# A change to a kernel

A Trainium2 kernel in Tile. Each change is traced through the code before it is run; then its result is given, and at the end why.

## The inputs

From the reference program:

~~~python
D_MODEL = 1024
BATCH = 1
SEQ = 256
DEPTH = 2
N_MIXERS = 2
N_SB_LAYERS = (DEPTH + 1) // 2
N_MLA_LAYERS = DEPTH // 2
Q_BLOCK = 128
EPS = 1e-6
SB_HEADS = 16
SB_HEAD_DIM = D_MODEL // SB_HEADS
MLA_HEADS = 16
MLA_Q_LORA = 256
MLA_KV_LORA = 128
MLA_NOPE_DIM = 64
MLA_ROPE_DIM = 32
MLA_V_DIM = 64
ROPE_THETA = 10000.0
D_FF = 2816
FFN_RESIDUAL_WEIGHT = 0.5
N_NORMS_PER_LAYER = 6
N_A_LAYERS = DEPTH // 2
N_B_LAYERS = DEPTH - N_A_LAYERS
PLE_DIM = 256
NORM_EPS = 1e-6
GATED_NORM_EPS = 1e-5
SSM_EXPAND = 2
D_INNER = SSM_EXPAND * D_MODEL
SSM_HEADDIM = 64
SSM_HEADS = D_INNER // SSM_HEADDIM
SSM_GROUPS = 8
SSM_HPG = SSM_HEADS // SSM_GROUPS
SSM_STATE = 128
CONV_K = 4
CONV_DIM = D_INNER + 2 * SSM_GROUPS * SSM_STATE
D_IN_PROJ = D_INNER + CONV_DIM + SSM_HEADS
SSD_CHUNK = 128
HEAD_DIM = 64
N_Q_HEADS = D_MODEL // HEAD_DIM
N_KV_HEADS = 2
Q_PER_KV = N_Q_HEADS // N_KV_HEADS
WINDOW = 128
ROT_DIM = HEAD_DIM // 4
ROPE_THETA_2 = 500000.0
PEER_HEADS = 8
N_KEYS = 128
def setup_inputs(seed=0):
    out = dict(first_inputs(seed))
    for name, value in second_inputs(seed + 1).items():
        if name != "x":
            out[name + "_2"] = value
    return out
def setup_inputs(seed=0):
    import zlib
    import numpy as np
    out = dict(_drawn_inputs(seed))
    spreads = {}
    factors = {'ssm_conv_b_2': 3.175,
     'ssm_D_2': 2.99,
     'kv_norm_2': 5.363,
     'kv_b_2': 5.688,
     'attn_norm_2': 8.0,
     'q_b_2': 8.0,
     'sinks_2': 8.0,
     'o_b_2': 15.421,
     'ple_norm_2': 6.93}
    for name, (base, spread) in spreads.items():
        noise = np.random.default_rng([zlib.crc32(name.encode()), seed]).standard_normal(out[name].shape)
        drawn = base * np.exp(spread * noise) if base else spread * noise
        out[name] = __import__('jax').numpy.asarray(drawn.astype(out[name].dtype))
    for name, factor in factors.items():
        out[name] = (out[name] * factor).astype(out[name].dtype)
    return out
~~~

## The kernel

This version passes the check below. Parts that the changes do not touch are left out, as marked.

~~~python
import math
from contextlib import ExitStack
import numpy as np
import concourse.bass as bass
import concourse.tile as tile
from concourse import mybir
from concourse._compat import with_exitstack
F32 = mybir.dt.float32
F32R = mybir.dt.float32r
BF16 = mybir.dt.bfloat16
F16 = mybir.dt.float16
I32 = mybir.dt.int32
U32 = mybir.dt.uint32
AF = mybir.ActivationFunctionType
ALU = mybir.AluOpType
AX = mybir.AxisListType
PSUM = bass.MemoryType.PSUM
P = 128
D = 1024
KD = D // P
T = 2
S = 256
NEG = -1.0e30
VERY_NEG = -3.0e38
DFF = 2816
NCH = DFF // 256
NHB = DFF // P
GC = {}
# ... lines 29 to 36 left out
NGC = _n
ROWS = {}
# ... lines 39 to 46 left out
NROW = _n
STAIR = [16 // (a + 1) for a in range(16)]
STAIR_OFF = [sum(STAIR[:a]) for a in range(16)]
NCAND = sum(STAIR)
VFROM = 30
UTICK = 1.3
EMP = 0
EM = lambda nc, h: nc.gpsimd if EMP & 1 << h % 2 else nc.vector
MEET = lambda nc: nc.gpsimd
GW = 2.6
LO0 = 24
LO1 = 72
LOS = 2
CW = 1.0
HS0 = 1
FF = 3
MAN0 = 4
MANE = {mybir.EngineType.DVE}
ELAG = 1
HOT = "gaga"
GSCALE = 2.0 ** 15
HEAD = 4
TLAG = 1
SBLEAD = 1
MLAPOOL = (7, 8)
AHEAD = 4
OLAG = 2
SSM_ORDER = (8, 9, 10, 11, 4, 5, 6, 7, 2, 3)
LEAD = 7
LATE = 6
MLAG = 1
NLAG = 2
LENT = 4
NOT_LENDING = ("mamba", "peer0", "peer1", "final")
VAHEAD = 8
RAW = 4
CONV = 3
NA = 4
NB = 4
GA = 1
REGION = {mybir.EngineType.PE, mybir.EngineType.Activation, mybir.EngineType.DVE,
          mybir.EngineType.Pool}
class Unit:
    def __init__(self, ap, kb, cols):
        self.ap, self.kb, self.cols, self.n = ap, kb, cols, kb * cols
        self.eng = None
        self.hi = self.lo = None
class Stream:
    RAW = RAW
    CONV = CONV
# ... lines 97 to 110 left out
    def enter(self):
        self.phase += 1
        self.extra, self.lent = None, 0
    def lend(self, pool, n):
        self.extra, self.lent = pool, n
    def lend_ahead(self, places):
        self.ahead = places, self.phase + 1
    def dma(self, upto):
        while self.d < min(upto, len(self.units)):
            u = self.units[self.d]
            raw = self.k.sp.tile([P, 1024], F32, tag="raw", bufs=self.RAW, name="raw")
            self.k.nc.sync.dma_start(raw[:, : u.n], u.ap)
            self.raw[self.d] = raw
            self.d += 1
    def place(self, u):
# ... lines 126 to 133 left out
        for way in ways:
# ... lines 135 to 138 left out
            if len(live) < bufs:
                live.append(self.c)
                return pool, bufs
        return None
    def conv(self, upto):
        nc = self.k.nc
        while self.c < min(upto, len(self.units)):
# ... lines 146 to 152 left out
            if isinstance(pool, list):
                hi, lo = pool[0]
                pool.append(pool.pop(0))
            else:
                hi = pool.tile([P, 1024], F32R, tag="whi", bufs=bufs, name="whi")
                lo = pool.tile([P, 1024], F32R, tag="wlo", bufs=bufs, name="wlo")
# ... lines 159 to 164 left out
            self.c += 1
    def take(self, n=1, conv=True):
        self.i += self.held
        self.held = n
        self.conv(self.i + n + (AHEAD if conv else 0))
        assert self.c >= self.i + n
        return self.units[self.i : self.i + n]
class HT:
    def __init__(self, hi, lo, r=None):
        self.hi, self.lo, self.r = hi, lo, r
    def blk(self, k, sl):
        return self.hi[:, k, sl], self.lo[:, k, sl]
class HTs:
    def __init__(self, parts):
        self.parts = parts
    def blk(self, k, sl):
        return self.parts[k // 8].blk(k % 8, sl)
class Next:
    def __init__(self, k, gname, where="ht", late=False):
        pool = k.hp if where == "ht" else k.kvp if where == "at" else where
        where = where if where in ("ht", "at") else "hs"
        self.late = late
        self.k, self.gname = k, gname
        self.both = pool.tile([P, 2, KD, S], F32R, tag=where, name=where)
        self.hi, self.lo = self.both[:, 0], self.both[:, 1]
        rm = k.sm.tile([P, 2, T], F32, tag="r", bufs=3, name="r")
        self.r, self.ms = rm[:, 0, :], rm[:, 1, :]
        self.src = [k.x[:, t, :] for t in range(T)]
    def blk(self, k, sl):
        return self.hi[:, k, sl], self.lo[:, k, sl]
    def trans(self, t):
        k = self.k
        self.trs = [k.tr(), k.tr()]
        for b in (0, 1, 4, 5, 2, 3, 6, 7):
            k.nc.tensor.transpose(
                self.at(b), self.src[t][:, b * P : (b + 1) * P], k.ident
            )
    def at(self, b):
        j = b // 4 * 2 + b % 2
        return self.trs[b // 2 % 2][:, j * P : (j + 1) * P]
    def splits(self, t, pairs=range(4)):
        sl = slice(t * P, (t + 1) * P)
        for pr in pairs:
            for b in (2 * pr, 2 * pr + 1):
                self.k.nc.scalar.activation(self.hi[:, b, sl], self.at(b), AF.Copy,
                                            scale=self.k.gcol(self.gname, b))
            for b in (2 * pr, 2 * pr + 1):
                self.k.nc.vector.scalar_tensor_tensor(
                    self.lo[:, b, sl], self.at(b), self.k.gcol(self.gname, b),
                    self.hi[:, b, sl].bitcast(F32), ALU.mult, ALU.subtract)
    def stats(self, t, pool):
        ts = slice(t, t + 1)
        self.k.rstd(self.r[:, ts], self.k.sumsq_x(t, pool), D, 1e-6, ms=self.ms[:, ts])
class Kern:
    def __init__(self, ctx, tc, aps):
        self.ctx, self.tc, self.nc, self.a = ctx, tc, tc.nc, aps
        nc = self.nc
        self.cp = ctx.enter_context(tc.tile_pool(name="const", bufs=1))
        self.sp = ctx.enter_context(tc.tile_pool(name="stream", bufs=1))
        self.hp = ctx.enter_context(tc.tile_pool(name="ht", bufs=1))
        self.sm = ctx.enter_context(tc.tile_pool(name="small", bufs=2))
        self.ps = ctx.enter_context(tc.tile_pool(name="acc", bufs=3, space=PSUM))
        self.pt = ctx.enter_context(tc.tile_pool(name="tr", bufs=2, space=PSUM))
        self.nm = 0
        self.bg = None
        self.credit = 0.0
        self.last_act = None
        self.nx = self.region = self.spec = self.spec_next = self.kvp = None
    def consts(self):
        nc, cp = self.nc, self.cp
        self.x = cp.tile([P, T, D], F32, name="x")
        for t in range(T):
            nc.scalar.dma_start(self.x[:, t, :], self.a["x"][t * P : (t + 1) * P, :])
        self.gc = cp.tile([P, NGC], F32, name="gc")
        nc.scalar.dma_start(self.gc, self.a["gcols"])
        self.ident = cp.tile([P, P], F32, name="ident")
        nc.gpsimd.memset(self.ident, 0.0)
        nc.gpsimd.affine_select(
            out=self.ident, in_=self.ident, compare_op=ALU.not_equal, fill=1.0,
            base=0, pattern=[[-1, P]], channel_multiplier=1,
        )
        self.identb = cp.tile([P, P], BF16, name="identb")
        nc.gpsimd.tensor_copy(self.identb, self.ident)
        self.mhalf = cp.tile([P, 16], F32, name="mhalf")
        nc.gpsimd.memset(self.mhalf, -0.5)
    def tri(self, pool, name, dtype, n, keep, other, base, step, mult):
        t = pool.tile([P, n], dtype, name=name)
        self.nc.gpsimd.memset(t, keep)
        self.nc.gpsimd.affine_select(
            out=t, in_=t, compare_op=ALU.is_ge, fill=other, base=base,
            pattern=[[step, n]], channel_multiplier=mult,
        )
        return t
    def row(self, pool, name, tag=None, bufs=1):
        off, w = ROWS[name]
        t = pool.tile([P, w], F32, tag=tag or ("row_" + name), bufs=bufs, name="row_" + name)
        self.nc.scalar.dma_start(t, self.a["rows"][0:1, off : off + w].broadcast_to([P, w]))
        return t
    def gcol(self, name, i=0):
        c = GC[name] + i
        return self.gc[:, c : c + 1]
    def mm3(self, out, lh, ll, rh, rl, start, stop):
        mm = self.nc.tensor.matmul
        mm(out, lh, rh, start=start, stop=False, skip_group_check=True)
        mm(out, lh, rl, start=False, stop=False, skip_group_check=True)
        mm(out, ll, rh, start=False, stop=stop, skip_group_check=True)
    def split(self, src, shape, tag, pool, bufs=1):
        hi = pool.tile(shape, F32R, tag=tag + "h", bufs=bufs, name=tag + "h")
        lo = pool.tile(shape, F32R, tag=tag + "l", bufs=bufs, name=tag + "l")
        self.split_into(hi, lo, src)
        return hi, lo
    def split_into(self, hi, lo, src, gain=None):
        nc = self.nc
        if gain is None:
            nc.scalar.copy(hi, src)
            nc.vector.tensor_tensor(lo, src, hi.bitcast(F32), ALU.subtract)
        else:
            nc.scalar.activation(hi, src, AF.Copy, scale=gain)
            nc.vector.scalar_tensor_tensor(
                lo, src, gain, hi.bitcast(F32), ALU.mult, ALU.subtract
            )
    def rstd(self, out, ss, n, eps, mul=1.0, ms=None):
        w = 1.0 / (mul * mul)
        g = self.nc.gpsimd
        ms = out if ms is None else ms
        g.tensor_scalar(ms, ss, w / n, w * eps, ALU.mult, ALU.add)
        g.tensor_tensor(out, ms, self.mhalf[:, : out.shape[1]], ALU.pow)
    def junk(self, pool):
        if isinstance(pool, bass.AP):
            return pool
        return pool.tile([P, D], BF16, tag="junk", bufs=1, name="junk")
    def sumsq_x(self, t, pool):
        s1 = self.sm.tile([P, 1], F32, tag="s1", bufs=4, name="s1")
        self.nc.scalar.activation(self.junk(pool), self.x[:, t, :], AF.Square, accum_out=s1)
        return s1
    def begin(self, pool):
        if self.nx is None:
            gname, where = self.spec
            self.nx = Next(self, gname, where or pool, where is None)
            if not self.nx.late:
                self.nx.trans(0)
                self.nx.splits(0)
                self.nx.stats(0, pool)
        nx, self.nx = self.nx, None
        return nx
    def tail_mid(self, t, left):
        if t == 1 and left == self.when and self.nx is not None:
            self.nx.trans(0)
    def tail_step(self, t, sq, fin, pool=None):
        if t == 0:
# ... lines 315 to 318 left out
            if self.spec_next is not None and self.spec_next[1] is not None:
                self.nx = Next(self, *self.spec_next)
                self.when = 0 if self.s.held < 3 else 1
            return
        nx = self.nx
        self.tail_mid(1, 0)
        if nx is not None:
            nx.splits(0, range(3))
        sq(1)
        for h in range(2):
            fin(1, h)
        if nx is not None:
            nx.splits(0, range(3, 4))
            nx.stats(0, pool)
    def open_region(self):
        self.region = ExitStack()
        self.region.enter_context(self.tc.manual_schedule(engines=REGION))
    def close_region(self):
        if self.region is not None:
            self.region.close()
            self.region = None
    def second(self, nx, pool):
        if nx.late:
            return
        nx.trans(1)
        nx.splits(1)
    def head_done(self, nx, pool):
        nx.stats(1, pool)
        self.s.conv(self.s.i + self.s.held + AHEAD)
        self.close_region()
    def head_units(self):
        return HEAD if self.s.lent >= 4 else 3
    def tick(self, budget=1.0):
        self.credit = min(self.credit + budget, budget) if self.bg is None else self.credit + budget
        while self.bg is not None and self.credit > 0:
            try:
                self.credit -= next(self.bg) or 1.0
            except StopIteration:
                self.bg = None
                self.credit = 0.0
    def drain_bg(self):
        while self.bg is not None:
            self.tick()
        self.credit = 0.0
    def chunk_n(self, acc, ht, units, kb0, nk, t, cols):
        k = kb0
        for u in units:
            for kk in range(u.kb):
                sl = slice(t * P, (t + 1) * P)
                self.mm3(
                    acc[:, t, :cols], ht.hi[:, k, sl], ht.lo[:, k, sl],
                    u.hi[:, kk, :], u.lo[:, kk, :], k == 0, k == nk - 1,
                )
                k += 1
    def nat(self, acc, ht, cols, head=None, mid=None, tick=0):
        i = 0
        while i < 4:
            at_head = head is not None and i == 0
            n = self.head_units() if at_head else 1
            us = self.s.take(n, conv=not at_head)
            for t in range(T):
                for j, u in enumerate(us):
                    if at_head and t == 0 and j == n - 1:
                        self.second(ht, head)
                    self.chunk_n(acc, ht, [u], 2 * (i + j), KD, t, cols)
            if at_head:
                self.head_done(ht, head)
            i += n
            self.tick(tick * n)
            if mid is not None and i in mid:
                mid[i]()
    def wide(self, accs, ht, nk, head=None, mid=None, tail=None):
        k = 0
        while k < nk:
            at_head = head is not None and k == 0
            end = min(max(self.s.lent, 3), 4)
            at_tail = tail is not None and k == nk - end
            n = end if at_tail else self.head_units() if at_head else 1
            us = self.s.take(n, conv=not at_head)
            if at_tail:
                assert self.bg is None
                self.open_region()
            for t in range(T):
                for j, u in enumerate(us):
                    if at_head and t == 0 and j == n - 1:
                        self.second(ht, head)
                    if at_tail:
                        self.tail_mid(t, n - j)
                    for h in range(2):
                        sl = slice(t * P, (t + 1) * P)
                        hs = slice(h * 512, (h + 1) * 512)
                        self.mm3(
                            accs[t][:, h, :], *ht.blk(k + j, sl),
                            u.hi[:, 0, hs], u.lo[:, 0, hs], k + j == 0, k + j == nk - 1,
                        )
                if at_tail:
                    self.tail_step(t, *tail)
            if at_head:
                self.head_done(ht, head)
            k += n
            if mid is not None and k in mid:
                mid[k]()
            self.tick(n)
    def chunk_t(self, acc, ht, nk, kb0, units):
        k = kb0
        for u in units:
            for kk in range(u.kb):
                for b in range(u.cols // P):
                    self.mm3t(acc[:, b // 2, (b % 2) * S : (b % 2 + 1) * S], u, kk, b, ht, k, nk)
                k += 1
    def mm3t(self, out, u, kk, b, ht, k, nk):
        mm = self.nc.tensor.matmul
        wh, wl = u.hi[:, kk, b * P : (b + 1) * P], u.lo[:, kk, b * P : (b + 1) * P]
        first, last = k == 0 and b % 2 == 0, k == nk - 1
        mm(out, wh, ht.hi[:, k, :], start=first, stop=False, skip_group_check=True)
        mm(out, wh, ht.lo[:, k, :], start=False, stop=False, skip_group_check=True)
        mm(out, wl, ht.hi[:, k, :], start=False, stop=last, skip_group_check=True)
    def log_exp_table(self):
        with ExitStack() as es:
            if self.last_act is not None:
                es.enter_context(self.tc.issue_after(self.last_act))
            self.nc.scalar.preload_act_table_set("natural_log_exp_and_others")
            return self.traced()
    def traced(self):
        return self.nc.cur_bb.bb.instructions[-1]
    def acc(self):
        return self.ps.tile([P, 2, 512], F32, tag="acc", name="acc")
    def tr(self):
        return self.pt.tile([P, 512], F32, tag="tr", name="tr")
    def post_norm(self, accs, grow, pool, mul):
        nc = self.nc
        r, tmp = {}, {}
        def sq(t):
            s1 = self.sm.tile([P, 1], F32, tag="s1", bufs=4, name="s1")
            nc.scalar.activation(
                self.junk(pool).rearrange("p (h c) -> p h c", h=2), accs[t], AF.Square, accum_out=s1
            )
            r[t] = self.sm.tile([P, 1], F32, tag="rp", bufs=4, name="rp")
            self.rstd(r[t], s1, D, 1e-6, mul)
            for h in range(2):
                hs = slice(h * 512, (h + 1) * 512)
                tmp[t, h] = pool.tile([P, 512], F32, tag="ptmp", bufs=3, name="ptmp")
                nc.vector.tensor_tensor(tmp[t, h], accs[t][:, h, :], grow[:, hs], ALU.mult)
        def fin(t, h):
            xt = self.x[:, t, h * 512 : (h + 1) * 512]
            nc.vector.scalar_tensor_tensor(xt, tmp[t, h], r[t], xt, ALU.mult, ALU.add)
        return sq, fin, pool
    def add_x(self, accs, pool):
        def fin(t, h):
            xt = self.x[:, t, h * 512 : (h + 1) * 512]
            self.nc.vector.tensor_tensor(xt, xt, accs[t][:, h, :], ALU.add)
        return (lambda t: None), fin, pool
    def chunk_units(self, name, n, cols=512, kb=2):
        a = self.a[name]
        return [Unit(a[i], kb, cols) for i in range(n)]
    def wide_units(self, ap, nk):
        return [Unit(ap[k * P : (k + 1) * P, :], 1, 1024) for k in range(nk)]
    def ffn_units(self, l, w):
        a = self.a["ffn_in"]
        u = [Unit(a[l, w, i], 2, 512) for i in range(NCH * 4)]
        return u + self.wide_units(self.a["ffn_out"][l, w], NHB)
    def ffn(self, l, w):
        nc = self.nc
        with self.tc.tile_pool(name=f"ffn{l}{w}", bufs=1, reuse_waits="tile") as p:
            ht = self.begin(p)
            hid = HT(
                p.tile([P, NHB, S], F32R, name="hidh"), p.tile([P, NHB, S], F32R, name="hidl")
            )
            pend = None
            def flush():
                nonlocal pend
                if pend is None:
                    return
                c, hs = pend
                pend = None
                tr = self.tr()
                for j in range(2):
                    for t in range(T):
                        nc.tensor.transpose(
                            tr[:, j * S + t * P : j * S + (t + 1) * P],
                            hs[t][:, j * P : (j + 1) * P], self.ident,
                        )
                sl = slice(2 * c, 2 * c + 2)
                self.split_into(
                    hid.hi[:, sl, :].rearrange("p a b -> p (a b)"),
                    hid.lo[:, sl, :].rearrange("p a b -> p (a b)"), tr,
                )
            for c in range(NCH):
                acc = self.acc()
                self.nat(acc, ht, 512, p if c == 0 else None, {2: flush})
                if c == 0:
                    grow = self.row(p, f"post{l}{w}")
                hs = []
                for t in range(T):
                    r = ht.r[:, t : t + 1]
                    sg = p.tile([P, 256], F32, tag="sg", bufs=4, name="sg")
                    nc.scalar.activation(sg, acc[:, t, 0:256], AF.Silu, scale=r)
                    self.last_act = self.traced()
                    hd = p.tile([P, 256], F32, tag="hd", bufs=4, name="hd")
                    nc.vector.scalar_tensor_tensor(
                        hd, acc[:, t, 256:512], r, sg, ALU.mult, ALU.mult
                    )
                    hs.append(hd)
                pend = (c, hs)
            accs = [self.acc(), self.acc()]
            self.wide(accs, hid, NHB, mid={3: flush}, tail=self.post_norm(accs, grow, p, 0.5))
    def ot_pair(self, ot, pr, V, A):
        nc = self.nc
        o = self.tr()
        for hh in range(2):
            h = 2 * pr + hh
            b = slice(64 * hh, 64 * hh + 64)
            Ah = A(h)
            nc.tensor.matmul(o[b, 0:256], V(0, h), Ah[:, 0:256], start=True, stop=False,
                             skip_group_check=True)
            nc.tensor.matmul(o[b, 128:256], V(1, h), Ah[:, 256:384], start=False, stop=True,
                             skip_group_check=True)
        self.split_into(ot.hi[:, pr, :], ot.lo[:, pr, :], o[:, 0:256])
    def sb_units(self):
        return self.wide_units(self.a["sb_v"], 8) + self.chunk_units("sb_qk", 16) + \
            self.wide_units(self.a["sb_out"], 8)
    def sb(self):
        nc = self.nc
        with self.tc.tile_pool(name=f"sb", bufs=1, reuse_waits="tile") as p:
            ht = self.begin(p)
            accs = [self.acc(), self.acc()]
            self.wide(accs, ht, KD, head=p)
            grow = self.row(p, "postm0")
            smask = self.tri(p, "smask", BF16, P, 0.0, NEG, -1, 1, -1)
            ones = p.tile([P, 2, P], F32, name="ones")
            nc.gpsimd.memset(ones, -1.0)
            nc.gpsimd.affine_select(
                out=ones[:, 0, :], in_=ones[:, 0, :], compare_op=ALU.is_ge, fill=0.0, base=0,
                pattern=[[-1, P]], channel_multiplier=1)
            minus = p.tile([P, 2, P], F32R, name="minus")
            nc.gpsimd.tensor_copy(minus, ones)
            nu, nones = minus[:, 0, :], minus[:, 1, :]
            qT = p.tile([P, 8, S], F32, name="qT")
            kT = p.tile([P, 8, S], F32, name="kT")
            V = p.tile([P, T, D], F32, name="V")
            ot = HT(p.tile([P, 8, S], F32R, name="oth"), p.tile([P, 8, S], F32R, name="otl"))
# ... lines 560 to 562 left out
            def logits(n):
                zz = self.acc()
                for hh in range(2):
                    b, z = slice(64 * hh, 64 * hh + 64), zz[:, hh, :]
                    mm(z[:, 0:256], kT[b, n, 0:128], qT[b, n, :], start=True, stop=False,
                       skip_group_check=True)
# ... lines 569 to 572 left out
                e = p.tile([P, 2, 384], F32, tag="sbe", bufs=2, name="sbe")
# ... lines 574 to 579 left out
            def weights(zz, sp):
# ... lines 581 to 588 left out
                A = p.tile([P, 2, 384], F32, tag="A", bufs=2, name="A")
# ... lines 590 to 592 left out
            def steps():
                zs, As = {}, {}
                for n in range(10):
                    if 0 <= n - 2:
                        A = As.pop(n - 2)
                        self.ot_pair(ot, n - 2, lambda t, h: V[:, t, h * 64 : (h + 1) * 64],
                                     lambda h: A[:, h % 2, :])
                    if n < 8:
                        zs[n] = logits(n)
# ... lines 602 to 611 left out
            for c in range(4):
                acc = self.acc()
                for i in range(4):
                    self.chunk_t(acc, ht, KD, 2 * i, self.s.take(1))
                    if c > 0 and i % 2 == 1:
                        next(gen)
# ... lines 618 to 621 left out
                nc.vector.tensor_tensor(
                    kT[:, 2 * c : 2 * c + 2, :], acc[:, 1, :].rearrange("p (a b) -> p a b", a=2),
                    rb2, ALU.mult)
            self.out_product(ot, gen, SBLEAD, lambda accs: self.post_norm(accs, grow, p, 1.0))
    def spread(self, pool, r):
        tr = self.tr()
        for t in range(T):
            self.nc.tensor.matmul(
                tr[:, t * P : (t + 1) * P], r[:, t : t + 1].broadcast_to([P, P]), self.ident,
                start=True, stop=True, skip_group_check=True)
        rb = pool.tile([P, S], F32, name="rb")
        self.nc.scalar.copy(rb, tr[:, 0:S])
        return rb
    def rope_table(self, p, pos_name, freq_name, n):
        nc = self.nc
        fr = self.row(p, freq_name)
        posi = p.tile([P, T], I32, name="posi")
        nc.scalar.dma_start(posi, self.a[pos_name])
        pos = p.tile([P, T], F32, name="pos")
        nc.vector.tensor_copy(pos, posi)
        ang = p.tile([P, T, n], F32, name="ang")
        for t in range(T):
            nc.vector.tensor_scalar(ang[:, t, :], fr, pos[:, t : t + 1], None, ALU.mult)
        kk = p.tile([P, T, n], F32, name="kk")
# ... lines 646 to 657 left out
        sin = p.tile([P, T, n], F32, name="sin")
        cos = p.tile([P, T, n], F32, name="cos")
        half = p.tile([P, 1], F32, name="halfpi")
        nc.gpsimd.memset(half, math.pi / 2)
        nc.scalar.activation(sin, ang, AF.Sin)
        nc.scalar.activation(kk, ang, AF.Abs)
        nc.scalar.activation(cos, kk, AF.Sin, bias=half, scale=-1.0)
        self.last_act = self.traced()
        self.log_exp_table()
        return cos, sin
    def rope(self, p, dst1, dst2, x1, x2, cos, sin, shape, eng=None):
# ... lines 669 to 672 left out
        t1, t2, t3, t4 = (
            p.tile([P, *shape], F32, tag=f"rt{way}{j}", bufs=2 if eng is None else 1, name=f"rt{j}")
# ... lines 675 to 683 left out
    def soft_pair(self, p, sc, scale, nsink=None, sink=None):
        nc = self.nc
        cols = (slice(0, 128), slice(128, 384))
        mx = p.tile([P, T, 2], F32, tag="mx", bufs=3, name="mx")
        for t, sl in enumerate(cols):
            nc.vector.tensor_reduce(mx[:, t, :], sc[:, :, sl], AX.X, ALU.max)
        z = p.tile([P, T, 2], F32, tag="z", bufs=3, name="z")
        if sink is None:
            nc.vector.tensor_scalar(mx, mx, -scale, None, ALU.mult)
        else:
            es = p.tile([P, T, 2], F32, tag="es", bufs=3, name="es")
# ... lines 695 to 697 left out
        pr = p.tile([P, 2, 384], F32, tag="pr", bufs=3, name="pr")
# ... lines 699 to 713 left out
    def soft_tr(self, p, pr):
        nc = self.nc
        PT = p.tile([P, 2, 384], F32, tag="PT", bufs=3, name="PT")
        for hh in range(2):
            tr = self.tr()
            for b in range(3):
                nc.tensor.transpose(
                    tr[:, b * P : (b + 1) * P], pr[:, hh, b * P : (b + 1) * P], self.ident
                )
            nc.scalar.copy(PT[:, hh, :], tr[:, 0:384])
        return PT
    def soft_attn(self, p, ot, scores, soft, V, tail, filler=None):
        def steps():
            ps, pts = {}, {}
            for n in range(8 + OLAG):
# ... lines 729 to 736 left out
                if 0 <= q < 8:
                    PT = pts.pop(q)
# ... lines 739 to 744 left out
        self.out_product(ot, steps(), 4 + OLAG, tail)
    def out_product(self, ot, steps, lead, tail):
        self.bg, self.credit = steps, 0.0
        for _ in range(lead):
            self.tick()
        accs = [self.acc(), self.acc()]
        self.wide(accs, ot, KD, tail=tail(accs))
    def mla_units(self):
        us = self.chunk_units("mla_in", 4, 416) + self.chunk_units("mla_uq", 3) + \
            self.wide_units(self.a["mla_ukn"], 1) + self.wide_units(self.a["mla_uv"], 1) + \
            self.wide_units(self.a["mla_out"], 8)
        for n in MLAPOOL:
            us[n].eng = self.nc.gpsimd
        return us
    def mla(self):
        nc = self.nc
        with self.tc.tile_pool(name=f"mla", bufs=1, reuse_waits="tile") as p:
# ... lines 762 to 764 left out
            pe = early.enter_context(
                self.tc.tile_pool(name="mla_in", bufs=1, reuse_waits="tile"))
# ... lines 767 to 769 left out
            cT = HT(p.tile([P, 3, S], F32R, name="cth"), p.tile([P, 3, S], F32R, name="ctl"))
            cn = pe.tile([P, T, 416], F32, name="cn")
            rr = p.tile([P, T, 2], F32, name="rr")
            ss = p.tile([P, T, 2], F32, name="css")
            em = p.tile([P, T], F32, name="em")
# ... lines 775 to 798 left out
            kT = p.tile([96, 16, S], F32, name="kT")
            krn = p.tile([P, T, 1, 32], F32, name="krn")
            for t in range(T):
                kr = pe.tile([P, 1, 32], F32, tag="kr", bufs=2, name="kr")
# ... lines 803 to 806 left out
            q = pe.tile([P, T, 16, 96], F32, name="q")
# ... lines 808 to 839 left out
            qT = p.tile([96, 16, S], F32, name="qT")
# ... lines 841 to 852 left out
            late = early.enter_context(
                self.tc.tile_pool(name="mla_out", bufs=1, reuse_waits="tile"))
            grow = self.row(late, "postm1")
            ot = HT(p.tile([P, 8, S], F32R, name="oth"), p.tile([P, 8, S], F32R, name="otl"))
            V = p.tile([P, T, D], F32, name="V")
            def values():
                (u,) = self.s.take(1)
                for t in range(T):
                    acc = self.acc()
                    for h in range(2):
                        sl = slice(t * P, (t + 1) * P)
                        hs = slice(h * 512, (h + 1) * 512)
                        self.mm3(acc[:, h, :], cT.hi[:, 2, sl], cT.lo[:, 2, sl], u.hi[:, 0, hs],
                                 u.lo[:, 0, hs], True, True)
                    nc.vector.tensor_scalar(V[:, t, :].rearrange("p (h c) -> p h c", h=2), acc,
                                            rr[:, t, 1:2], None, ALU.mult)
            scale = 1.0 / math.sqrt(96.0)
            def scores(h, sc):
                k = dict(start=False, stop=False, **kw)
                mm(sc[:, 0:128], qT[:, h, 0:128], kT[:, h, 0:128], start=True, stop=False, **kw)
                mm(sc[:, 128:384], qT[:, h, 128:256], kT[:, h, :], **k)
                mm(sc[:, 0:128], self.identb, cmask, **k)
                mm(sc[:, 256:384], self.identb, cmask, **k)
# ... lines 876 to 879 left out
    def mamba_units(self):
        zx = self.chunk_units("ssm_zx", 48)
        us = zx[:8] + [Unit(self.a["ssm_dt"], 8, 32)]
        for c in SSM_ORDER:
            us += zx[4 * c : 4 * c + 4]
        return us + self.wide_units(self.a["ssm_out"], 16)
    def mamba(self):
        nc = self.nc
        with self.tc.tile_pool(name=f"mamba", bufs=1, reuse_waits="tile") as p:
            mm = nc.tensor.matmul
            early = ExitStack()
            pe = early.enter_context(
                self.tc.tile_pool(name="mamba_in", bufs=1, reuse_waits="tile"))
            ht = self.begin(pe)
            zs = p.tile([P, 16, S], F32, name="zs")
            for c in range(2):
                acc = self.acc()
                self.nat(acc, ht, 512, pe if c == 0 else None)
                for t in range(T):
                    zn = pe.tile([P, 512], F32, tag="zn", bufs=2, name="zn")
# ... lines 900 to 907 left out
                if c == 0:
                    hs = Next(self, "ssm", pe)
                    for t in range(T):
                        hs.src[t] = pe.tile([P, D], F32, tag="hn", bufs=1, name="hn")
# ... lines 912 to 920 left out
            ones = p.tile([P, P], F32, name="ones")
            nc.gpsimd.memset(ones, 1.0)
            sel = p.tile([96, 32], BF16, name="sel")
# ... lines 924 to 926 left out
            nsel = p.tile([96, 32], BF16, name="nsel")
            nc.vector.tensor_scalar(nsel, sel, -1.0, None, ALU.mult)
            xs = p.tile([P, 16, S], F32, name="xs")
            bc = pe.tile([P, 16, S], F32, name="bc")
            dt = p.tile([P, T, 32], F32, name="dt")
# ... lines 932 to 939 left out
            dtT = pe.tile([32, S], F32, name="dtT")
# ... lines 941 to 947 left out
            e = p.tile([P, T, 32], F32, name="dte")
# ... lines 949 to 955 left out
            av = p.tile([P, T, 32], F32, name="av")
            nc.vector.tensor_tensor(av, dt, alog.unsqueeze(1).broadcast_to([P, T, 32]), ALU.mult)
            parts = p.tile([96, S], BF16, name="parts")
            def sums():
# ... lines 960 to 962 left out
                rest = p.tile([32, S], F32, name="rest")
                nc.scalar.mul(rest, tr[0:32, 0:256], -1.0)
                for b in range(3):
                    bs = slice(32 * b, 32 * b + 32)
                    nc.scalar.copy(parts[bs, :], rest)
                    if b < 2:
                        back = p.tile([32, S], BF16, tag="back", bufs=2, name="back")
                        nc.scalar.copy(back, rest)
                        nc.vector.tensor_tensor(rest, rest, back, ALU.subtract)
            X = p.tile([P, T, 2048], F32, name="X")
            cbs = p.tile([P, 8, 384], F32, name="cbs")
            def values(g):
                for t in range(T):
                    tr = self.tr()
                    for j in range(4):
                        nc.tensor.transpose(tr[:, j * P : (j + 1) * P],
                                            xs[:, 4 * g + j, t * P : (t + 1) * P], self.ident)
                    nc.vector.tensor_tensor(
                        X[:, t, g * 512 : (g + 1) * 512].rearrange("p (h d) -> p h d", d=64),
                        tr.rearrange("p (h d) -> p h d", d=64),
                        dt[:, t, 8 * g : 8 * g + 8].unsqueeze(2).broadcast_to([P, 8, 64]), ALU.mult)
            def cb(g):
                cp_ = self.tr()
                Bt, Ct = bc[:, g, :], bc[:, 8 + g, :]
                mm(cp_[:, 0:256], Bt[:, 0:128], Ct, start=True, stop=False, **kw)
                mm(cp_[:, 256:384], Bt[:, 128:256], Ct[:, 128:256], start=False, stop=True, **kw)
                nc.scalar.copy(cbs[:, g, :], cp_[:, 0:384])
            def side():
                for g in range(8):
                    cb(g)
                    yield 1.0
                for g in range(4):
                    values(g)
                    yield 1.0
            for n, c in enumerate(SSM_ORDER):
# ... lines 998 to 1012 left out
                else:
                    for b in range(4):
                        blk = (c - 4) * 4 + b
                        u = acc[:, b // 2, (b % 2) * S : (b % 2 + 1) * S]
                        cv = pe.tile([P, S], F32, tag="cv", bufs=3, name="cv")
# ... lines 1018 to 1027 left out
            late = early.enter_context(
                self.tc.tile_pool(name="mamba_out", bufs=1, reuse_waits="tile"))
            pre = self.log_exp_table()
            ys = self.hp.tile([P, 2, KD, S], F32R, tag="ht", name="ys")
            yt = HTs([
                HT(ys[:, 0], ys[:, 1]),
                HT(p.tile([P, 8, S], F32R, name="yth2"), p.tile([P, 8, S], F32R, name="ytl2")),
            ])
            def pair_m(pr):
# ... lines 1037 to 1049 left out
                E = late.tile([P, 2, 384], F32, tag="E", bufs=2, name="E")
                with self.tc.issue_after(pre):
                    nc.scalar.activation(E, sg[:, :, 0:384], AF.Exp)
                M = late.tile([P, 2, 384], F32, tag="M", bufs=MLAG + 1, name="M")
# ... lines 1054 to 1056 left out
            def pair_y(pr, M, yg):
# ... lines 1058 to 1069 left out
                sq = late.tile([P, S], F32, tag="sq", bufs=2 + NLAG, name="sq")
                nc.scalar.activation(sq, yg[:, j, :], AF.Square)
                return sq
            eps5 = p.tile([P, 1], F32, name="eps5")
            nc.gpsimd.memset(eps5, 1e-5)
            def group_norm(g, yg, sqs):
# ... lines 1076 to 1078 left out
                r = late.tile([P, S], F32, tag="gr", bufs=2, name="gr")
# ... lines 1080 to 1082 left out
                for j in range(2):
                    pr = 2 * g + j
                    yn = late.tile([P, S], F32, tag="yn", bufs=2, name="yn")
# ... lines 1086 to 1088 left out
            def groups():
                ms, norms = [], []
                for pr in range(15 + MLAG + NLAG):
# ... lines 1092 to 1096 left out
                    if 0 <= q < 16:
                        if q % 2 == 0:
                            yg = late.tile([P, 2, S], F32, tag="yg", bufs=2, name="yg")
# ... lines 1100 to 1112 left out
    def shared_kv(self, kvp, ht):
        nc = self.nc
        with self.tc.tile_pool(name=f"kvtmp", bufs=1, reuse_waits="tile") as p:
            cos, sin = self.rope_table(p, "pos2", "freq2", 8)
            self.cos2 = kvp.tile([P, T, 8], F32, name="cos2")
            self.sin2 = kvp.tile([P, T, 8], F32, name="sin2")
# ... lines 1119 to 1125 left out
            kT = kvp.tile([P, 2, S], F32, name="kT2")
            V = kvp.tile([P, T, 128], F32, name="V2")
            for t in range(T):
                kv = p.tile([P, 128], F32, tag="kvn", bufs=2, name="kvn")
# ... lines 1130 to 1133 left out
                kd = p.tile([P, 2, 2, 64], F32, tag="kd", bufs=2, name="kd")
# ... lines 1135 to 1146 left out
    def swa_units(self):
        q = self.chunk_units("swa_q", 8)
        return q[:4] + self.chunk_units("kv_w", 2, 256, 4) + q[4:] + \
            self.wide_units(self.a["swa_o"], 8)
    def swa(self):
        nc = self.nc
        with self.tc.tile_pool(name=f"swa", bufs=1, reuse_waits="tile") as p:
            mm = nc.tensor.matmul
            ht = self.begin(p)
            q = p.tile([P, T, D], F32, name="q")
# ... lines 1157 to 1167 left out
            nsk = p.tile([P, 16], F32, name="nsk")
            nc.vector.tensor_scalar(nsk, sk, -1.0, None, ALU.mult)
            mask = p.tile([P, 384], BF16, name="wmask")
# ... lines 1171 to 1188 left out
            qT = p.tile([P, 8, S], F32, name="qT")
# ... lines 1190 to 1198 left out
            ot = HT(p.tile([P, 8, S], F32R, name="oth"), p.tile([P, 8, S], F32R, name="otl"))
            def scores(h, sc):
                pr, b, g = h // 2, slice(64 * (h % 2), 64 * (h % 2) + 64), h // 8
                kw = dict(start=False, stop=False, skip_group_check=True)
                mm(sc[:, 0:128], qT[b, pr, 0:128], self.kT2[b, g, 0:128], start=True, stop=False,
                   skip_group_check=True)
                mm(sc[:, 128:384], qT[b, pr, 128:256], self.kT2[b, g, :], **kw)
                mm(sc, self.identb, mask, **kw)
            def soft(n, sc):
                hs = slice(2 * n, 2 * n + 2)
                return self.soft_pair(p, sc, 0.125, nsk[:, hs], sk[:, hs])
# ... lines 1210 to 1225 left out
    def v_after(self, c):
        n = 32 - VFROM
        return list(range(max(c - VFROM, 0) * P // n, max(c - VFROM + 1, 0) * P // n))
    def peer(self, l):
# ... lines 1230 to 1233 left out
        with ExitStack() as es:
            def pool(st, name):
                return st.enter_context(
                    self.tc.tile_pool(name=f"{name}{l}", bufs=1, reuse_waits="tile"))
            p = pool(es, "peer")
            WA, WB = 64, 80
            Wa = p.tile([P, WA, S], F32, name="Wa")
            Wb = Wc = None
            hs = Next(self, f"peer{l}", p)
            key2 = p.tile([P, 2, S], F16, name="key2")
            gate2 = p.tile([P, 2, S], F32, name="gate2")
# ... lines 1245 to 1248 left out
            keys = tk.tile([P, 2, P], F32, name="keys")
            qt = []
            tv = tk.tile([P, T, 2, 8, 16], F32, name="tv")
            ti = tk.tile([P, T, 2, 8, 16], U32, name="ti")
            flushed = built = 0
            def W(i0, i1):
                if i1 <= WA:
                    return Wa[:, i0:i1, :]
                return Wc[:, i0 - WA : i1 - WA, :] if i1 <= WB else Wb[:, i0 - WB : i1 - WB, :]
            def half_scores():
                for c in range(4):
# ... lines 1260 to 1262 left out
                    for t in range(T):
# ... lines 1264 to 1267 left out
                        s = tk.tile([P, 4, P], F32, tag="s", bufs=2, name="s")
# ... lines 1269 to 1271 left out
                        for b in range(4):
                            hd, cc = 2 * c + b // 2, b % 2
                            s2 = tk.tile([P, P], F32, tag="s2", bufs=2, name="s2")
# ... lines 1275 to 1281 left out
            def choose():
                tf = tk.tile([P, T, 2, 8, 16], F32, name="tf")
                v.tensor_copy(tf, ti)
                v.tensor_scalar(tf[:, :, 0], tf[:, :, 0], 128.0, None, ALU.mult)
                io = tk.tile([P, NCAND], F32, name="io")
# ... lines 1287 to 1289 left out
                for t in range(T):
                    cs = tk.tile([P, 8, NCAND], F32, tag="cs", bufs=1, name="cs")
                    ci = tk.tile([P, 8, NCAND], F32, tag="ci", bufs=1, name="ci")
# ... lines 1293 to 1302 left out
                    best = tk.tile([P, 8, 16], F32, tag="best", bufs=1, name="best")
                    idx = tk.tile([P, 8, 16], F32, tag="idx", bufs=1, name="idx")
                    eqs = {}
                    for hd in range(8 + ELAG):
                        if hd < 8:
                            s2 = tk.tile([P, NCAND], F32, tag="c2", bufs=2, name="c2")
                            pu = tk.tile([P, 16], U32, tag="pu", bufs=2, name="pu")
                            pf = tk.tile([P, 16], F32, tag="pf", bufs=2, name="pf")
# ... lines 1311 to 1318 left out
                            eq = eqs[hd] = tk.tile([P, 16, NCAND], F32, tag="eq", bufs=ELAG + 1, name="eq")
# ... lines 1320 to 1330 left out
                    dif = tk.tile([P, 8, 16], F32, tag="dif", bufs=1, name="dif")
# ... lines 1332 to 1334 left out
                    zz = tk.tile([P, 8], F32, tag="zz", bufs=1, name="zz")
# ... lines 1336 to 1339 left out
                    ix = tk.tile([P, 3, P], I32, tag="ix", bufs=1, name="ix")
                    fx = tk.tile([P, 2, P], F32, tag="fx", bufs=1, name="fx")
# ... lines 1342 to 1353 left out
                    gh = tk.tile([P, P], F16, tag="gh", bufs=1, name="gh")
# ... lines 1355 to 1359 left out
            def gates():
                nonlocal built
                iof = hot.tile([P, P], F16, name="iof")
# ... lines 1363 to 1380 left out
                for n0 in range(0, S, 8):
                    gp = self.acc()
                    for j in range(0, 8, 2):
                        n = n0 + j
                        eq = hot.tile([P, 2, 2, P], F16, tag="eq", bufs=NB, name="eq")
# ... lines 1386 to 1389 left out
                        A = hot.tile([P, 2, 2, P], F16, tag="A", bufs=NA, name="A")
# ... lines 1391 to 1411 left out
            def search():
                nonlocal Wb, Wc, hot
                yield from half_scores()
                yield from choose()
                self.close_region()
                temp.close()
                Wb = pool(es, "peerb").tile([P, P - WB, S], F32, name="Wb")
                Wc = self.hp.tile([P, WB - WA, S], F32, tag="ht", name="Wc")
                hot = pool(temp, "hot")
                yield from gates()
                temp.close()
            pend = None
            def first_chunk():
                acc = self.acc()
                self.nat(acc, ht, 512, tk)
                gas = []
                for t in range(T):
                    gas.append(tk.tile([P, 512], F32, tag="ga", bufs=2, name="ga"))
                    nc.scalar.activation(gas[t], acc[:, t, :], AF.Gelu, scale=ht.r[:, t : t + 1])
                return gas
            def first_flush(gas):
                nonlocal flushed
                for t in range(T):
                    tr = self.tr()
                    for j in range(4):
                        nc.tensor.transpose(tr[:, j * P : (j + 1) * P],
                                            gas[t][:, j * P : (j + 1) * P], self.ident)
                    nc.scalar.copy(W(0, 4)[:, :, t * P : (t + 1) * P],
                                   tr.rearrange("p (a b) -> p a b", a=4))
                flushed = 4
            def scaled(t):
                hs.src[t] = tk.tile([P, D], F32, tag="q", bufs=2, name="hn")
                nc.gpsimd.tensor_scalar(hs.src[t], self.x[:, t, :], ht.r[:, t : t + 1], None,
                                        ALU.mult)
            def flush():
                nonlocal pend
                if pend is not None:
                    w, ga = pend
                    MEET(nc).tensor_tensor(w, ga, w, ALU.mult)
                    pend = None
            def u_pair(i, tick=0):
# ... lines 1453 to 1465 left out
                if built > 0:
                    ga = gl.tile([P, 512], F32, tag="ga", bufs=GA, name="ga")
# ... lines 1468 to 1476 left out
            for c in range(4):
# ... lines 1478 to 1490 left out
                q = tk.tile([P, 4, S], F32, tag="q", bufs=2, name="q")
# ... lines 1492 to 1503 left out
            def v_split(i):
                return self.split(W(i, i + 1)[:, 0, :], [P, S], "w", vp, 3)
            parts = {0: v_split(0)}
            lent = None
            for c in range(VFROM, 32):
                if self.v_after(c)[0] >= WB and not lent:
                    lent = [self.hp.tile([P, 2, 2, 1024], F32R, tag="ht", name="lent")]
# ... lines 1511 to 1543 left out
    def ple_units(self, l):
        return [Unit(self.a["p"][l].rearrange("p k s -> p (k s)"), 2, S)] + \
            self.wide_units(self.a["ple_proj"][l], 2) + self.wide_units(self.a["ple_gate"][l], 8)
    def ple(self, l):
        nc = self.nc
        with self.tc.tile_pool(name=f"ple{l}", bufs=1, reuse_waits="tile") as p:
            ht = self.begin(p)
            e = p.tile([P, T, 2, 512], F32, name="e")
# ... lines 1552 to 1570 left out
            def sq(t):
                g[t] = p.tile([P, 2, 512], F32, tag="sgm", bufs=2, name="sgm")
                for h in range(2):
                    nc.scalar.activation(g[t][:, h, :], accs[t][:, h, :], AF.Sigmoid,
                                         scale=ht.r[:, t : t + 1])
                for h in range(2):
                    nc.vector.tensor_tensor(g[t][:, h, :], g[t][:, h, :], e[:, t, h, :], ALU.mult)
            def fin(t, h):
                xt = self.x[:, t, h * 512 : (h + 1) * 512]
                nc.vector.tensor_tensor(xt, xt, g[t][:, h, :], ALU.add)
            self.wide(accs, ht, KD, head=p, tail=(sq, fin, p))
    def final(self, out):
        nc = self.nc
        with self.tc.tile_pool(name=f"final", bufs=1, reuse_waits="tile") as p:
            self.close_region()
            grow = self.row(p, "final")
            for t in range(T):
                s1 = self.sumsq_x(t, p)
                r = self.sm.tile([P, 1], F32, tag="rp", bufs=4, name="rp")
                self.rstd(r, s1, D, 1e-6)
                o = p.tile([P, D], F32, tag="o", bufs=2, name="o")
                nc.vector.scalar_tensor_tensor(o, self.x[:, t, :], r, grow, ALU.mult, ALU.mult)
                nc.sync.dma_start(out[t * P : (t + 1) * P, :], o)
    def dump(self, out):
        self.close_region()
        for t in range(T):
            self.nc.sync.dma_start(out[t * P : (t + 1) * P, :], self.x[:, t, :])
ALL = ("ffn00", "sb", "ffn01", "ffn10", "mla", "ffn11", "mamba", "peer0", "ple0", "swa",
       "peer1", "ple1", "final")
NORM = {
# ... lines 1601 to 1606 left out
def build_kernel(ctx: ExitStack, tc: tile.TileContext, aps, out, phases=ALL):
# ... lines 1608 to 1619 left out
    for n, f in enumerate(phases):
        k.spec = NORM.get(f)
        k.spec_next = NORM.get(phases[n + 1]) if n + 1 < len(phases) else None
        if f == "ple0" or f == "swa" and k.kvp is None:
            k.kvp = kv.enter_context(tc.tile_pool(name="kv", bufs=1))
        lent = ExitStack()
        k.s.enter()
        if f not in NOT_LENDING:
            k.s.lend(lent.enter_context(
                tc.tile_pool(name=f"lent_{f}", bufs=1, reuse_waits="tile")),
# ... lines 1630 to 1646 left out
def _c(a):
    return np.ascontiguousarray(a)
def _chunks(w, cols=512, kb=2):
    K, N = w.shape
    a = w.reshape(K // (P * kb), kb, P, N // cols, cols)
    return _c(a.transpose(3, 0, 2, 1, 4)).reshape(-1, P, kb * cols)
# ... lines 1653 to 1655 left out
    def col(v):
        return v.reshape(-1, P).T
# ... lines 1658 to 1720 left out
def kernel(**inputs):
# ... lines 1722 to 1726 left out
    aps = {
        n[3:-5]: nc.dram_tensor(n, v.shape, mybir.dt.from_np(v.dtype), kind="ExternalInput").ap()
        for n, v in arrays.items()
    }
    out = nc.dram_tensor("out_0_dram", (S, D), F32, kind="ExternalOutput").ap()
# ... lines 1732 to 1736 left out
~~~

## The check

Each version is built for the chip and then run in the instruction-level simulator with its race detector on. The run must end, and the outputs must be finite and agree with the reference within bounds. A version can fail by a data race, a semaphore race, a deadlock, NaN or inf, wrong values, a read of memory that it has not written, or a refusal by the build. The simulator fills memory that was never written with NaN and refuses most reads of bytes that still belong to an earlier tile. Tile gives a tile its slot at its first write; tiles of one tag take their slots in the order in which the code first writes them, while other ready work may be reordered; a deadlock over slots is found when the kernel is built.

## Change 1, to the kernel above

~~~diff
--- before.py
+++ after.py
@@ -58,6 +58,9 @@
 LO1 = 72
 LOS = 2
 CW = 1.0
+FNAT = 2
+FM0 = 2
+FENG = lambda nc: nc.gpsimd
 HS0 = 1
 FF = 3
 MAN0 = 4
@@ -503,12 +506,23 @@
                     hid.hi[:, sl, :].rearrange("p a b -> p (a b)"),
                     hid.lo[:, sl, :].rearrange("p a b -> p (a b)"), tr,
                 )
-            for c in range(NCH):
+            hs = Next(self, f"ffn{l}{w}", p)
+            def scaled(t):
+                hs.src[t] = p.tile([P, D], F32, tag="hn", bufs=2, name="hn")
+                FENG(nc).tensor_scalar(hs.src[t], self.x[:, t, :], ht.r[:, t : t + 1], None,
+                                       ALU.mult)
+            def prepare(t):
+                hs.trans(t)
+                hs.splits(t)
+            for c in range(FNAT):
                 acc = self.acc()
-                self.nat(acc, ht, 512, p if c == 0 else None, {2: flush})
+                self.nat(acc, ht, 512, p if c == 0 else None,
+                         {1: flush, FM0: lambda: prepare(0)} if c > 0 else None)
                 if c == 0:
                     grow = self.row(p, f"post{l}{w}")
-                hs = []
+                    for t in range(T):
+                        scaled(t)
+                hds = []
                 for t in range(T):
                     r = ht.r[:, t : t + 1]
                     sg = p.tile([P, 256], F32, tag="sg", bufs=4, name="sg")
@@ -518,10 +532,26 @@
                     nc.vector.scalar_tensor_tensor(
                         hd, acc[:, t, 256:512], r, sg, ALU.mult, ALU.mult
                     )
-                    hs.append(hd)
-                pend = (c, hs)
+                    hds.append(hd)
+                pend = (c, hds)
+            if FNAT == 1:
+                prepare(0)
+            prepare(1)
+            for c in range(FNAT, NCH):
+                acc = self.acc()
+                for i in range(4):
+                    self.chunk_t(acc, hs, KD, 2 * i, self.s.take(1))
+                    if i == 0:
+                        flush()
+                sg = p.tile([P, 512], F32, tag="sgt", bufs=2, name="sgt")
+                nc.scalar.activation(sg, acc[:, 0, :], AF.Silu)
+                self.last_act = self.traced()
+                nc.vector.tensor_tensor(sg, acc[:, 1, :], sg, ALU.mult)
+                sl = slice(2 * c, 2 * c + 2)
+                self.split_into(hid.hi[:, sl, :].rearrange("p a b -> p (a b)"),
+                                hid.lo[:, sl, :].rearrange("p a b -> p (a b)"), sg)
             accs = [self.acc(), self.acc()]
-            self.wide(accs, hid, NHB, mid={3: flush}, tail=self.post_norm(accs, grow, p, 0.5))
+            self.wide(accs, hid, NHB, tail=self.post_norm(accs, grow, p, 0.5))
     def ot_pair(self, ot, pr, V, A):
         nc = self.nc
         o = self.tr()
~~~

### Trace

1. Hunks in order.
 - Constants `FNAT = 2`, `FM0 = 2`, `FENG` (Pool).
 - In `ffn`: a second `Next` named `hs` in pool `p` (tag "hs", [P,2,8,256] F32R, plus a `sm` tile of tag "r"); `scaled` writes tag "hn" (bufs 2, [P,1024] F32); `prepare` transposes through tag "tr" and splits into `hs`.
 - The token-major loop now runs c = 0, 1 only; its mid table is None for c = 0 and `{1: flush, 2: prepare(0)}` for c = 1. The list `hs` becomes `hds`.
 - New loop c = 2..10: `chunk_t` into `acc`, tag "sgt" (bufs 2, [P,512] F32), then direct writes to `hid`.
 - `wide` loses `mid={3: flush}`.

2. Names. Does `hs` clash with the inner uses? `flush` has `c, hs = pend`, which makes `hs` local to `flush`; `pend` holds `(c, hds)`. `scaled` and `prepare` close over the outer `hs`, which after the rename is never rebound in `ffn`. `sl` and `sg` are reassigned only after their earlier uses. The names are consistent.

3. Tag "hs" in pool `p`. `Next` takes tag "hs" when `where` is neither "ht" nor "at". Could `ht` from `self.begin(p)` occupy the same one-slot tag? That happens only if the spec's place is None, and then `late` is True and `begin` and `second` do no transposes. The old `ffn` fills `ht` nowhere else (`nat` only calls `second` and `head_done`), so for it to pass, its spec must not be late. Hence `ht` lies in `hp` with tag "ht" (or in "at"), and `hs` has its slot in `p` to itself. The table `NORM` itself is left out.

4. Gain name. `Next(self, f"ffn{l}{w}", p)` reads `gcol("ffn00", b)` and so on. The keys of `GC` are left out; nothing printed contradicts the name, and the rows and peer gains follow the same pattern. This stays an unseen lookup and is not guessed at.

5. Values of `hs`. `scaled(t)` computes x·r with `ht.r[:, t:t+1]`. Is r for both t written first? r for t = 0 comes from `stats(0, …)` in `begin` or the previous tail; r for t = 1 from `head_done` → `nx.stats(1, pool)`, called inside `nat` for c = 0, before `scaled`. Both are traced writes on Pool, and the reader is on Pool too; Tile orders the pair. The Trainium skill (GPSIMD Engine Reference) says consecutive Pool instructions are no barrier between cores; here each partition reads its own r, on the same core. x is not altered until `fin` in the tail, and that write comes after these reads in the trace. The operands are SBUF F32 with a [P,1] scalar, and no PSUM is touched from Pool.
 The splits then give hi+lo = x·r·gain, which is the full norm. The old form was (x·gain)·W·r; the same product. `chunk_t` outputs therefore need no scale, and the new `Silu` has none. Correct.

6. Trips of the first loop.
 - c = 0: `nat` with head: n is 4 or 3. With 4, i becomes 4 and the loop ends; with 3 one more unit is taken. mid is None and is guarded by `mid is not None`. The region is closed in `head_done`, before `scaled`. pend = (0, …).
 - c = 1: head None, n = 1. After the first unit i = 1: `flush` transposes chunk 0 into one "tr" tile and writes `hid` blocks 0, 1. At i = 2: `prepare(0)`. pend = (1, …).
 - After: `FNAT == 1` false; `prepare(1)`.
 - c = 2, i = 0: `flush` writes `hid` blocks 2, 3. Later calls find pend None.
 - c = 2..10 write blocks 4..21. All 22 blocks are covered once, before `wide` reads any. The removed mid entry would have flushed a pending chunk 10; none is pending now.

7. PSUM. "tr" has 2 slots of one bank, "acc" 3 of two banks: 8 banks, unchanged. Can `prepare` block itself? `flush` uses slot A and its reader is `split_into`, traced right after. `trans(0)` takes two tiles, filled by eight transposes, then `splits` reads both. No tile is held while a third is requested: `prepare(1)` gets its pair after `splits(0)`'s reads. The open `acc` of c = 1 lies in other banks, so the transposes do not disturb its bits. No cycle.

8. Accumulation in `chunk_t`. Each unit is kb = 2, cols = 512, so b = 0..3. First trip i = 0, kk = 0, k = 0: b = 0 starts in bank 0, columns 0-255; b = 1 has start False, columns 256-511. The Trainium skill (PSUM) says `first_mm` clears bits over the whole 2 KiB bank in the written quadrants, so b = 1 overwrites on clear bits. b = 2 starts bank 1, b = 3 follows likewise. All 128 partitions are written, so no quadrant is partial. Middle trip i = 2: k = 4, 5, no start. Last: i = 3, k = 6, 7, stop at 7. No second start reaches a bank once its sums are open. PE completes matmuls in program order by the same skill. Does the interleaved `flush` at i = 0 matter? It writes a "tr" bank only.

9. Meaning of the columns. The old code used `acc[:, t, 0:256]` as gate and 256:512 as up, over weight columns 0-255 and 256-511. Transposed, b = 0, 1 (gate) land in `acc[:, 0, :]` as block·256 + token; b = 2, 3 (up) in `acc[:, 1, :]`. `sg` = silu(gate)·up has layout (block, token), and `hid.hi[:, 2c:2c+2, :]` flattened is the same layout, which also matches `tr[:, j*S + t*P …]` in `flush`. Right order.

10. Operands. `nc.vector.tensor_tensor(sg, acc[:, 1, :], sg)` has one PSUM and one SBUF input, in place with equal patterns. ScalarE reads one bank, 512 elements. `split_into` reads F32 SBUF and writes F32R, and VectorE takes two SBUF inputs, both starting at partition 0. "sgt" with 2 slots: the readers of each tile are traced before the next use. Legal.

11. Weight stream. Each chunk still takes 4 units, in order: 11·4 = 44, then 22 wide units. In `chunk_t` a unit's last read precedes the next `take`. `place` is partly left out, but the pattern `self.s.take(1)` inside `chunk_t` brings no longer hold than a single-unit `nat` step. Lead and hold counts are unchanged.

12. Space. Old ffn pool: hid 44 KiB, sg 4, hd 4, junk 2, ptmp 6, row 4 = 64 KiB. Added: 16 + 8 + 4 = 28, making 92. Outside: x 8, small constants about 2, raw 16, whi/wlo 24, "ht" 16: about 66. Lent units at 8 KiB each; the count is left out, but with 4 it is 32. Sum about 190 of roughly 208 KiB. The kv pool opens only at "ple0" or "swa", after every ffn. The margin is not near 5 KiB under that count.

13. Release of "ht". The next phase's `Next` in the tail reuses "ht" once its readers finish; they are now chunks 0 and 1 only, earlier than before. The tile of tag "r" made by `hs` is never written, so it takes no slot at first write. `self.last_act` is taken directly after the `Silu`, so `traced()` returns an ACT instruction as `issue_after` expects. The manual region opens at the tail, where no new instruction stands.

14. Weighing. No fault found in order, bits, layout or coverage. The riskiest new access is the `chunk_t` read of `hs.hi[:, k, :]` over both token halves at c = 2; `prepare(1)` before the loop and `prepare(0)` at i = 2 of c = 1 close it. What remains open is the unseen gain name and the exact lent size. The forecast is a pass.

Verdict before the run: it passes the check (chance of passing: 85 in 100).

### Result

The version passed the check.

## Why change 1 passed

A near version read memory that it had not written, or went out of bounds:

~~~text
RuntimeError: Attempt to read data for sbuf tensor hidh_134 (id: 19) accessed memory that's uninitialized
~~~

From that version to this one:

~~~diff
--- before.py
+++ after.py
@@ -518,5 +518,5 @@
                 acc = self.acc()
                 self.nat(acc, ht, 512, p if c == 0 else None,
-                         {2: flush} if c < FNAT - 1 else {FM0: lambda: prepare(0)})
+                         {1: flush, FM0: lambda: prepare(0)} if c > 0 else None)
                 if c == 0:
                     grow = self.row(p, f"post{l}{w}")
@@ -535,4 +535,6 @@
                     hds.append(hd)
                 pend = (c, hds)
+            if FNAT == 1:
+                prepare(0)
             prepare(1)
             for c in range(FNAT, NCH):
~~~

The easiest place to break is the handover of `pend`. `flush` runs one chunk late, and `pend = (c, hds)` overwrites whatever was not flushed. With `FNAT = 2`, the line `{1: flush, FM0: lambda: prepare(0)} if c > 0 else None` flushes chunk 0 at i = 1 of c = 1, before `pend` becomes chunk 1. The `flush()` at `i == 0` of c = 2 then writes blocks 2 and 3, and chunks 2 to 10 write blocks 4 to 21 directly, so all 22 blocks exist before `wide` reads `hid`.

The near version had `{2: flush} if c < FNAT - 1 else {FM0: lambda: prepare(0)}`. At c = 0 its `pend` was None, so nothing was flushed. At c = 1 it ran only `prepare(0)`, and then `pend = (1, hds)` dropped chunk 0. Blocks 0 and 1 of `hidh` and `hidl` were never written, which fits the message about uninitialized `hidh_134`. The reader is likely the first matmul of `wide`.

The deciding rule comes from the code: each pending chunk must be flushed before `pend` is reassigned. The added `if FNAT == 1:` branch does nothing at this setting.

On a chip. No chip run of this version is shown, and a pass in the simulator leaves that open.

The trace in hindsight. The forecast was right. Step 6 decided it: walking c = 0, 1 and 2 showed every pending chunk flushed before `pend` is replaced, and 4 + 18 = 22 blocks covered. Recounted: the ffn pool is 64 + 28 = 92 KiB, and with 66 outside and four lent units at 32 it is 190 KiB. Step 4 rested on the left-out `GC` keys, step 3 on the left-out `NORM` table, step 11 on the partly left-out `place`, and step 12 on an assumed lent count. The pass settles for this build that the gain name exists, that the space fits and that the slots do not deadlock.

To carry over. When a change splits a loop whose results are flushed one iteration late through a single pending variable, walk the iterations around the split and check that each pending item is flushed before the variable is reassigned and before the whole buffer is read.
